# A change to a kernel

A Trainium2 kernel in raw Bass. Each change is traced through the code before it is run; then its result is given, and at the end why.

## The inputs

From the reference program:

~~~python
D_MODEL = 1024
BATCH = 1
SEQ = 1024
DEPTH = 2
N_MIXERS = 3
POOL_WINDOWS = (2, 4, 8, 16)
POOL_GROUPS = len(POOL_WINDOWS)
POOL_GROUP_DIM = D_MODEL // POOL_GROUPS
SGU_CHUNK = 128
SGU_WIDTH = D_MODEL
SGU_HEAD_DIM = 128
SGU_HEADS = SGU_WIDTH // SGU_HEAD_DIM
MLA_HEADS = 16
MLA_Q_LORA = 256
MLA_KV_LORA = 128
MLA_NOPE = 128
MLA_ROPE = 64
MLA_V = 128
ROPE_THETA = 10000.0
Q_BLOCK = 128
D_FF = 4 * D_MODEL
RMS_EPS = 1e-6
LN_EPS = 1e-5
MAX_POS_OFFSET = 4096
N_POOL_LAYERS = len(range(0, DEPTH, N_MIXERS))
N_SGU_LAYERS = len(range(1, DEPTH, N_MIXERS))
N_MLA_LAYERS = len(range(2, DEPTH, N_MIXERS))
DEPTH_2 = 1
GRID_W = 64
HEAD_DIM = 64
D_MIX = D_MODEL
A_HEADS = 8
A_KV_HEADS = 2
B_HEADS = 8
A_WIDTH = A_HEADS * HEAD_DIM
A_KV_WIDTH = A_KV_HEADS * HEAD_DIM
B_WIDTH = B_HEADS * HEAD_DIM
SPLITS = (A_WIDTH, A_KV_WIDTH, A_KV_WIDTH, A_WIDTH, B_WIDTH, B_WIDTH, B_WIDTH, B_WIDTH)
D_IN = sum(SPLITS)
AXIS_DIM = HEAD_DIM // 2
ROPE_PAIRS = AXIS_DIM // 2
def setup_inputs(seed=0):
    out = dict(first_inputs(seed))
    for name, value in second_inputs(seed + 1).items():
        if name != "x":
            out[name + "_2"] = value
    return out
def setup_inputs(seed=0):
    import zlib
    import numpy as np
    out = dict(_drawn_inputs(seed))
    spreads = {}
    factors = {'sgu_ln_g': 4.222,
     'sgu_ln_b': 8.0,
     'sgu_b_s': 2.808,
     'norm_gain_2': 8.0,
     'q_norm_a_2': 8.0,
     'k_norm_a_2': 8.0,
     'na_rpb_2': 35.89,
     'final_norm_gain_2': 7.776}
    for name, (base, spread) in spreads.items():
        noise = np.random.default_rng([zlib.crc32(name.encode()), seed]).standard_normal(out[name].shape)
        drawn = base * np.exp(spread * noise) if base else spread * noise
        out[name] = __import__('jax').numpy.asarray(drawn.astype(out[name].dtype))
    for name, factor in factors.items():
        out[name] = (out[name] * factor).astype(out[name].dtype)
    return out
~~~

## The kernel

This version passes the check below. Parts that the changes do not touch are left out, as marked.

~~~python
import concourse.bass as bass
import numpy as np
from concourse import mybir
F32 = mybir.dt.float32
F32R = mybir.dt.float32r
ALU = mybir.AluOpType
ACT = mybir.ActivationFunctionType
AX_X = mybir.AxisListType.X
P = 128
S = 1024
D = 1024
KT = D // P
NH = 2
H = S // NH
# ... lines 15 to 22 left out
WINDOWS = (2, 4, 8, 16)
# ... lines 24 to 94 left out
def build(nc, x_in, cols_in, const_in, ada_w, pool_w, sgu_in, sgu_ws, sgu_bs, sgu_out, w1, w2,
          rope_in, mask_in, w_in2, rpb, w_out2, out):
    top = [(nc.sbuf_base + 31) // 32 * 32]
    def sb(name, shape, dt=F32, at=None):
        size = 4 * int(np.prod(shape[1:]))
        where = top[0] if at is None else at
        if at is None:
            top[0] += (size + 31) // 32 * 32
        assert where + size <= nc.sbuf_usable_end, name
        return nc.alloc_sbuf_tensor_at(name, shape, dt, offset=where)
    cols = sb("cols", [P, NCOLS])
    const = sb("const", [P, NCONST])
    ones = sb("ones", [P, P])
# ... lines 108 to 114 left out
    std1 = sb("std1", [P, NH, 4])
    both = sb("both", [P, 4])
# ... lines 117 to 120 left out
    X = sb("X", [P, KT, S])
    h_at = top[0]
# ... lines 123 to 125 left out
    MB = sb("MB", [P, 2, FT, NH, 2 * H], F32R)
# ... lines 127 to 129 left out
    t_at = top[0]
# ... lines 131 to 133 left out
    NB = sb("NB", [P, 4, H], at=t_at)
    SUM = sb("SUM", [P, H])
    acc_at = top[0] = t_at + 16 * S
# ... lines 137 to 140 left out
    T3 = sb("T3", [P, 2, KH2, H], F32R, at=t_at)
# ... lines 142 to 152 left out
    Vhi = sb("Vhi", [P, 2, KT, P], F32R, at=t_at)
    Vlo = sb("Vlo", [P, 2, KT, P], F32R, at=t_at + 4 * 2 * S)
# ... lines 155 to 159 left out
    bstat = sb("bstat", [P, KT, 2, 6], at=t_at)
    mv = sb("mv", [P, KT, 2])
    vstd = sb("vstd", [P, KT])
# ... lines 163 to 169 stand in the diff
    PG = sb("PG", [P, KT, S], at=h_at)
    PF = sb("PF", [P, 16], at=m_at + 4 * H + 24 * (PAD + S) )
    acc2 = sb("acc2", [P, D], at=m_at + 28 * S)
# ... lines 173 to 185 left out
    squared = [sb(f"TB{i}", [P, H], at=t_at + at * S) for i, at in enumerate((4, 6, 10, 12))]
# ... lines 187 to 189 left out
    COS = sb("COS", [P, 2, H], at=t_at)
    RF = sb("RF", [P, 2, H], at=x_at + 16 * S)
    HR = sb("HR", [P, 2, 8])
    HX = sb("HX", [P, 4, P], at=t_at + 8 * S)
    VF = sb("VF", [P, NH, H], at=x_at + 26 * S)
# ... lines 195 to 204 left out
    SC = sb("biased", [P, 2, NI], at=t_at + 8 * S)
    PE_ = sb("probs", [P, 2, S], at=t_at)
# ... lines 207 to 210 left out
    PTh = sb("PTh", [P, 2, QT, H], F32R, at=h_at)
    PTl = sb("PTl", [P, 2, QT, H], F32R, at=h_at + 4 * KT * S)
# ... lines 213 to 215 left out
    hidden = nc.dram_tensor("hidden", (F // P, NH, P, 2 * H), F32).ap()
    PS_ALL = nc.alloc_psum_tensor("banks", [P, 8, H], F32)
    A, Dn, B6, B7 = PS_ALL[:, 0:2, :], PS_ALL[:, 2:6, :], PS_ALL[:, 6, :], PS_ALL[:, 7, :]
# ... lines 219 to 225 left out
    def half(hf):
        return slice(hf * H, (hf + 1) * H)
    def value_bank(c, t):
        return PS_ALL[:, ((0, 1, 3, 4, 5, 6, 7, 2), (0, 1, 3, 4, 5, 2, 0, 1))[c][t], :]
    def normed_tile(which, n):
        return X[:, n % KT, half(n // KT)] if which in (1, 3) else NB[:, n % 4, :]
# ... lines 232 to 244 left out
        kk, hf = {"B11": (k, 0), "B21": (KH2 + k, 0), "B22": (KH2 + k, 1), "T4": (k, 1)}[name]
        return Hhi[:, kk, half(hf)], Hlo[:, kk, half(hf)]
    def operand_at(base, q):
        slot, at = (base, q) if q < 4 else (1 - base, q - 4)
# ... lines 249 to 261 left out
        kk, hf = {"T1": (k, 0), "T3": (k, 1), "T2": (KH2 + k, 1), "T4": (KH2 + k, 0)}[name]
        return X[:, kk, half(hf)]
    def sum_shift(l, name, k):
        at = 3 * KT + KH2 + k
# ... lines 266 to 268 left out
    def stats(hf):
        return (B6, A[:, 1, :])[hf]
# ... lines 271 to 311 left out
    tb_ready = sem("tb_ready")
    ta_ready = sem("ta_ready")
    hi_done, lo_done = sem("hi_done"), sem("lo_done")
    sq_done, sum_done, stat_done = sem("square_done"), sem("sum_done"), sem("stat_done")
# ... lines 316 to 319 left out
    rstd_own, rstd_ready = sem("rstd_own"), sem("rstd_ready")
    x_sum, x_std, x_rstd = sem("x_sum"), sem("x_std"), sem("x_rstd")
    row_ready, row_copied = sem("row_ready"), sem("row_copied")
    x_paired, x_spread = sem("x_paired"), sem("x_spread")
# ... lines 324 to 331 left out
    x_home = [sem(f"x_home{hf}") for hf in range(NH)]
# ... lines 333 to 360 left out
    m_loaded = [[sem(f"m_loaded{par}{hf}") for hf in range(NH)] for par in range(2)]
# ... lines 362 to 390 left out
    def walk(eng, parts):
        do = {**dict.fromkeys(STEPS, nothing), **parts}
        T = Tally()
# ... lines 394 to 419 left out
        def norm(which, order="down"):
# ... lines 421 to 428 left out
        T.add(q=KT)
        do["pool"](T)
        T.add(u=21, ada=8, mod=4, w=2, c=1, b=16, g=1, d=16)
# ... lines 432 to 512 left out
        T.add(sp=1)
# ... lines 514 to 516 left out
        T.add(sp=1)
# ... lines 518 to 520 left out
        T.add(a=1)
        split(src_values(1, 0))
        do["values"](T, 0, range(1, 8))
        T.add(a=7)
        split(src_values(1, 1))
        do["values"](T, 1, range(5))
        T.add(a=5)
        split(src_in(sgu_in, 0))
        do["values"](T, 1, range(5, 8))
        T.add(a=3, c=4)
# ... lines 531 to 541 left out
        T.add(h=2 * KT)
# ... lines 543 to 545 left out
        T.add(sp=1)
# ... lines 547 to 549 left out
        T.add(sp=1)
        norm(4)
        ahead = [src_in(w_in2, c) for c in range(1, 13)] + [src_in(w_out2, c) for c in range(4)]
        for T.lead in range(2):
            do["ahead"](T, ahead[T.lead])
        T.lead = 2
# ... lines 556 to 560 left out
        T.add(c=-1)
        do["v_a"](T)
        T.add(a=2, c=1)
        step("silu", nxt(3), dict(a=4), 0)
        stores("vals", 0, P, P)
        T.add(d=8, o=8, ol=8)
# ... lines 567 to 594 left out
        T.add(x=2 * KT, d=16, h=2 * KT)
# ... lines 596 to 598 left out
    def load_head(eng, T, kind, i, e, what, ahead=0):
# ... lines 600 to 625 left out
    with block:
        @block.sync
        def _(sync):
# ... lines 629 to 635 left out
            def opening(T):
                for k in range(KT):
                    sync.dma_start(X[:, k, :], x_in[k * P:(k + 1) * P, :]).then_inc(x_loaded[k], 16)
                sync.dma_start(const[:], const_in).then_inc(const_loaded, 16)
# ... lines 640 to 650 left out
            def store_row(k, done):
                sync.wait_ge(d_free, done)
                sync.dma_start(x_saved[k * P:(k + 1) * P, :], X[:, k, :]).then_inc(x_stored, 16)
# ... lines 654 to 668 left out
            def reload_row(k):
                sync.dma_start(X[:, k, :], x_saved[k * P:(k + 1) * P, :]).then_inc(x_again[k], 16)
# ... lines 671 to 704 left out
            def spill(T):
                for k in range(KT):
                    sync.wait_ge(d_free, T("d", KT + k + 1 - 16))
                    sync.dma_start(x_saved[k * P:(k + 1) * P, :], X[:, k, :]).then_inc(x_stored, 16)
# ... lines 709 to 713 left out
            def split_x(T, hf):
                sync.wait_ge(x_stored, 16 * KT * T("sp"))
                for n, k in enumerate(LAST_SPLIT):
                    sync.wait_ge(lo_done, T("h", hf * KT + n + 1))
                    sync.dma_start(X[:, k, half(hf)], x_saved[k * P:(k + 1) * P, half(hf)]).then_inc(x_home[hf], 16)
            def project(T, j, gate, first, then=None):
                if first:
                    sync.wait_ge(x_stored, 16 * KT * T("sp"))
                    for k in range(KT):
                        sync.wait_ge(lo_done, T("h", k + 1 - KT))
                        sync.dma_start(X[:, k, :], x_saved[k * P:(k + 1) * P, :]).then_inc(x_back_first if k < FT else x_back, 16)
# ... lines 725 to 778 left out
            def attend(T, kind, i, before, last):
# ... lines 780 to 784 left out
                if not (last and kind == "B"):
# ... lines 786 to 805 left out
            def finish(T):
                for hf in range(NH):
                    for k in range(KT):
                        reach(sync, x_scaled, T("x", KT * hf + k + 1 - 16))
                        sync.dma_start(out[k * P:(k + 1) * P, half(hf)], X[:, k, half(hf)]).then_inc(out_done, 16)
                sync.wait_ge(out_done, 16 * KT * NH)
            walk(sync, dict(start=start, ahead=load, ada=lambda T, l, cc, q: load(T, src_ada(l, cc, q)),
                            split=load, opening=opening, pool=pool, spill=spill, fetch=fetch, first_tile=first_tile, fast=fast,
                            values=values, gates=gates,
                            split_x=split_x, project=project, spatial=spatial, rotation=rotation, finish=finish,
                            heads=heads, silu=silu, vals=vals, plain=plain, attend_start=attend_start, attend=attend))
        @block.gpsimd
        def _(pool):
            def start(T):
                nc.gpsimd.memset(ones[:], 1.0).then_inc(set_ready, 1)
# ... lines 821 to 823 left out
                nc.gpsimd.memset(PH[:, :, 0:PAD], 0.0).then_inc(set_ready, 1)
                nc.gpsimd.memset(PS[:, :, 0:PAD], 0.0).then_inc(set_ready, 1)
                pool.wait_ge(set_ready, 6)
                for g in range(4):
                    reach(pool, own_window, g)
                    a, b = (ones[:, 0:1], ones[:, 1:2]) if g == 0 else (window[:, g - 1:g], window[:, g - 1:g])
                    nc.gpsimd.tensor_tensor(window[:, g:g + 1], a, b, ALU.add).then_inc(own_window, 1)
            def add_squares(T, order, i):
# ... lines 832 to 835 left out
                pool.wait_ge(sq_done, T("q", i + 1))
                if k > 1:
                    last = max(n for n in range(i) if tile(order, n)[0] == hf)
                    pool.wait_ge(sum_done, T("s", adds(order, last)))
                else:
                    reach(pool, stat_done, T("st", 2 * hf if order == "down" else 0))
                first = SQ[:, (i - 1) % 2, :] if k == 1 else acc_sum[:]
                nc.gpsimd.tensor_tensor(acc_sum[:], first, SQ[:, i % 2, :], ALU.add).then_inc(sum_done, 1)
            def constant_term():
# ... lines 845 to 848 left out
                nc.gpsimd.tensor_tensor(window[:], window[:], ones[:, 0:4], ALU.subtract).then_inc(own_window, 1)
                pool.wait_ge(own_window, 6)
                pool.wait_ge(mod_done, 1)
                nc.gpsimd.tensor_tensor(shift[:].rearrange("p (g d) -> p g d", d=2),
# ... lines 853 to 863 stand in the diff
                    squares_of(T, j)
            def squares_of(T, j):
                for i in range(4 * j, 4 * j + 4):
                    add_squares(T, "pooled", i)
            def down(T, gate, l, c, then=None):
                if then not in (None, 4):
                    for i in range(2 * KT):
                        add_squares(T, "down", i)
            def right_sum(T, l, name, k):
                if name == "T1":
                    pool.wait_ge(lo_done, T("h"))
                    a, b = X[:, k, half(1)], X[:, k, half(0)]
                elif name == "T3":
                    pool.wait_ge(tb_ready, T("b", KH2 + k + 1 - KT))
                    pool.wait_ge(lo_done, T("h", k + 1 - KT))
                    a, b = X[:, KH2 + k, half(1)], X[:, k, half(1)]
                elif name == "T2":
                    pool.wait_ge(lo_done, T("h", KH2 + k + 1 - KT))
                    pool.wait_ge(sums_made, 16 * l + k + 1)
                    a, b = X[:, KH2 + k, half(1)], X[:, k, half(0)]
                else:
                    pool.wait_ge(lo_done, T("h", KH2 + k + 1 - 2 * KT))
                    pool.wait_ge(sums_made, 16 * l + 2 * KH2 + k + 1)
                    a, b = X[:, KH2 + k, half(0)], X[:, KH2 + k, half(1)]
                nc.gpsimd.tensor_tensor(sum_place(name, k), a, b, ALU.subtract).then_inc(sums_made, 1)
            def combine(T, l, name):
# ... lines 890 to 893 left out
            def project(T, j, gate, first, then=None):
                for i in range(4 * j, 4 * j + 4):
                    add_squares(T, "project", i)
            def last(T):
                for i in range(2 * KT):
                    add_squares(T, "down", i)
# ... lines 900 to 936 left out
            def gated(T, g, tile):
# ... lines 938 to 941 left out
                dst = X[part, bass.ds(tile, 1), half(hf)].rearrange("p a n -> p (a n)")
                nc.gpsimd.tensor_tensor(dst, OS[part, g % 2, :], dst, ALU.mult).then_inc(mixed_done, 1)
            def attend(T, kind, i, before, last):
                for u in range(PAIR):
# ... lines 946 to 955 left out
                    if (kind == "B") != last and u in (13, 14, 15):
# ... lines 957 to 963 left out
            def attend_end(T):
# ... lines 965 to 967 left out
                gated(T, -3, KT - 1)
                pool.wait_ge(mixed_done, T("vg", -2))
                scale(T, -1, "B")
# ... lines 971 to 977 stand in the diff
        def _(act):
            def start(T):
                act.wait_ge(cols_loaded, 16)
# ... lines 981 to 988 left out
            def square(T, order, i, dual=False, flip=0):
# ... lines 990 to 993 left out
                elif dual:
                    act.wait_ge(stat_done, T("st", i - 1))
                else:
                    last_hf, last_k = tile(order, i - 2)
                    if last_k >= summed(order):
                        act.wait_ge(stat_done, T("st", 3 * last_hf + last_k - 4 if order == "pooled" else 2 * last_hf + 2))
                    else:
                        act.wait_ge(sum_done, T("s", adds(order, i - 1 if last_k == 0 else i - 2)))
                nc.scalar.activation(SQ[:, i % 2, :], X[:, k ^ flip, half(hf)], ACT.Square).then_inc(sq_done, 1)
            def deviation(T, order, hf, dual=False):
                act.wait_ge(set_ready, 6)
                act.wait_ge(stat_done, T("st", complete(order, hf) if dual else (3 if order == "pooled" else 2) * (hf + 1)))
                reach(act, rstd_own, T("n", hf))
                if dual:
                    nc.scalar.activation(std1[:, hf, :], pair_of(hf, 0), ACT.Sqrt, scale=1.0 / D,
                                         bias=epsc[:, 0:1]).then_inc(std1_ready, 1)
                    act.wait_ge(both_ready, hf + 1)
                source = both[:] if dual else stats(hf)[:, 0:4]
                nc.scalar.activation(std[:], source, ACT.Sqrt, scale=1.0 / D,
                                     bias=epsc[:, 2:3] if dual else epsc[:, 0:1]).then_inc(std_ready, 1)
            def norm_hi(T, which, n):
                hf, k = n // KT, n % KT
                shift = 0.0 if which == 4 else mod[:, which // 2, (which % 2) * 3 * KT + k:(which % 2) * 3 * KT + k + 1]
                act.wait_ge(tb_ready, T("b", n + 1))
                nc.scalar.activation(Hhi[:, k, half(hf)], normed_tile(which, n), ACT.Identity, bias=shift).then_inc(hi_done, 1)
            def completed(T, order, i, at, then):
                act.wait_ge(d_free, at)
                square(T, order, i, then == 4, 6 if then == 1 else 0)
                if order == "down":
                    if i == 10:
                        deviation(T, order, 0, then == 4)
                    if i >= 14:
                        norm_hi(T, then, i - 14)
            def opening(T):
                act.wait_ge(set_ready, 6)
# ... lines 1029 to 1039 stand in the diff
                copy_row(1)
            def copy_row(cc):
                act.wait_ge(row_ready, cc + 1)
                act.wait_ge(unit_done, 4 * cc + 4)
# ... lines 1044 to 1046 left out
            def scaled(n):
                k = pooled_tile(n)
                act.wait_ge(po_ready, n + 1)
                nc.scalar.activation(PG[:, k, :], PO[:, k, :], ACT.Identity, scale=gain[:, 0, k:k + 1],
# ... lines 1051 to 1056 stand in the diff
                copy_row(2)
                for n in range(5, KT):
                    scaled(n)
                squares_of(T, 0)
# ... lines 1061 to 1065 left out
                    nc.scalar.activation(Whi[:, 1, at], stage[:, 20 % STAGES, at], ACT.Copy).then_inc(w_hi, 1)
                squares_of(T, 2)
                squares_of(T, 3)
# ... lines 1069 to 1078 stand in the diff
                    norm_hi(T, which, n)
            def down(T, gate, l, c, then=None):
                if then is not None:
                    for i in range(2 * KT):
                        completed(T, "down", i, T("d", i + 1), then)
# ... lines 1084 to 1086 left out
                if c + 2 < CHUNKS:
                    for hf in range(NH):
                        act.wait_ge(d_ready, T("d", KT * (hf + 1)))
                        nc.scalar.dma_start(*hidden_tiles(c + 2, hf)).then_inc(m_loaded[c % 2][hf], 16)
            def project(T, j, gate, first, then=None):
# ... lines 1092 to 1094 left out
                if then is not None:
                    for i in range(4):
                        completed(T, "project", 4 * j + i, T("d", i + 1), then)
            def combine(T, l, name):
# ... lines 1099 to 1107 left out
            def first_tile(T, l, i):
# ... lines 1109 to 1114 left out
                nc.scalar.activation(full, full, ACT.Square).then_inc(f_square, 1)
# ... lines 1116 to 1129 left out
            def hidden_hi(T, g, n):
# ... lines 1131 to 1141 left out
                nc.scalar.activation(full, full, ACT.Square).then_inc(m_square, 1)
# ... lines 1143 to 1145 left out
            def fast(T, l, p, base, unit, last):
# ... lines 1147 to 1179 left out
            def gates(T, j):
                for hf in range(NH):
                    for f in range(FT):
# ... lines 1183 to 1187 left out
                        nc.scalar.activation(X[:, j * FT + f, half(hf)], A[:, i % 2, :], ACT.Gelu).then_inc(a_free, 1)
# ... lines 1189 to 1203 left out
            def resplit(T):
                act.wait_ge(a_ready, T("a"))
                for hf in range(NH):
                    for k in range(KT):
                        act.wait_ge(d_free, T("d", 4 * (k // 2) + 2 * (k % 2) + hf + 1 - 2 * KT))
                        nc.scalar.activation(Hhi[:, k, half(hf)], X[:, k, half(hf)], ACT.Copy).then_inc(hi_done, 1)
            def upper(hf, ks):
                for k in ks:
                    nc.scalar.activation(Hhi[:, k, half(hf)], X[:, k, half(hf)], ACT.Copy).then_inc(hi_done, 1)
# ... lines 1213 to 1225 left out
            def last(T):
# ... lines 1227 to 1238 left out
            def heads(T, what, j, nf):
                for i in range(2 * nf):
# ... lines 1241 to 1250 left out
                    nc.scalar.activation(squared[r % len(squared)][:], head_bank(r), ACT.Square).then_inc(a_free, 1)
# ... lines 1252 to 1284 left out
            def silu(T, j):
                for i in range(4):
# ... lines 1287 to 1290 left out
                    nc.scalar.activation(X[:, j * FT + f, half(hf)], A[:, i % 2, :], ACT.Silu).then_inc(a_free, 1)
# ... lines 1292 to 1336 left out
            walk(act, dict(start=start, prepare=prepare, v_a=v_a, split=split, fetched_split=split, opening=opening,
                           norm=norm, pool=pool, down=down, values=values, gates=gates,
                           combine=combine, first_tile=first_tile, ops=ops, fast=fast,
                           normalise_v=normalise_v, resplit=resplit, project=project, heads=heads,
                           split_x=split_x, last_unit=last_unit, last=last, vals=vals, silu=silu, plain=plain, attend=attend, attend_end=attend_end))
        @block.vector
        def _(dve):
            own = [0]
            def chained(instruction):
                own[0] += 1
                instruction.then_inc(dve_own, 1)
                dve.wait_ge(dve_own, own[0])
# ... lines 1349 to 1377 left out
            def weights_lo(T, u, w, first, after):
# ... lines 1379 to 1381 left out
                ins = nc.vector.tensor_tensor(Wlo[:, w % 2, at], stage[:, u % STAGES, at],
                                              Whi[:, w % 2, at].bitcast(F32), ALU.subtract)
# ... lines 1384 to 1398 left out
            def invert(T, hf, dual=False):
                if dual:
                    dve.wait_ge(stat_done, T("st", complete("down", hf)))
# ... lines 1402 to 1407 left out
                    nc.vector.tensor_tensor(both[:], both[:], pair_of(hf, 1), ALU.add) \
                        .then_inc(both_ready, 1)
                dve.wait_ge(std_ready, T("n", hf + 1))
# ... lines 1411 to 1416 stand in the diff
                    nc.vector.reciprocal(std1[:, hf, :], std1[:, hf, :]).then_inc(x_rstd, 1)
            def normed(n):
                k = pooled_tile(n)
                for hf, bank in enumerate((B7, B6)):
                    dve.wait_ge(x_spread, hf + 1)
                    if n >= 2:
                        reach(dve, po_ready, n - 1)
                    nc.vector.scalar_tensor_tensor(out=PH[:, n % 2, PAD + hf * H:PAD + (hf + 1) * H],
                                                   in0=X[:, k, half(hf)], scalar=0.5 if k < 2 else 1.0, in1=bank,
                                                   op0=ALU.mult, op1=ALU.mult).then_inc(tb_ready, 1)
            def pooled_pair(n):
                k, x = pooled_tile(n), PH[:, n % 2]
                dve.wait_ge(tb_ready, 2 * n + 2)
                nc.vector.tensor_tensor(PO[:, k, 1:S], x[:, PAD:PAD + S - 1], x[:, PAD + 1:PAD + S], ALU.subtract)
                nc.vector.tensor_tensor(PO[:, k, 0:1], x[:, PAD:PAD + 1], x[:, PAD:PAD + 1],
# ... lines 1432 to 1444 stand in the diff
                chained(nc.vector.tensor_tensor(PF[:], last[:, PAD:PAD + 16],
                                                con("invc")[:, group * 16:(group + 1) * 16], ALU.mult))
                nc.vector.tensor_tensor(PO[:, k, 0:16], PF[:], PH[:, n % 2, PAD:PAD + 16],
                                        ALU.subtract).then_inc(po_ready, 1)
# ... lines 1449 to 1452 left out
                    ins = nc.vector.tensor_tensor(mod[:, 0, at], mod_columns(cc), col("ada_b0")[:, at], ALU.add)
                ins.then_inc(mod_done, 1)
            def pool(T):
# ... lines 1456 to 1469 stand in the diff
                    T.add(u=1, ada=1)
                first_mods(2, 2)
                dve.wait_ge(mod_done, 2)
                chained(nc.vector.tensor_tensor(pg[:], mod[:, 0, 2 * KT:3 * KT], col("pool_scale"), ALU.mult))
# ... lines 1474 to 1484 left out
                nc.vector.tensor_tensor(Wlo[:, 1, :], stage[:, 20 % STAGES, :], Whi[:, 1, :].bitcast(F32),
                                        ALU.subtract).then_inc(unit_done, 1)
# ... lines 1487 to 1489 left out
            def add_pooled(j):
                for i in range(4 * j, 4 * j + 4):
                    hf, k = i % 4 // 2, KT - 2 - 2 * j + i % 2
                    dve.wait_ge(d_ready, i + 1)
                    nc.vector.scalar_tensor_tensor(out=X[:, k, half(hf)], in0=pooled_bank(i),
                                                   scalar=pg[:, k:k + 1], in1=X[:, k, half(hf)],
                                                   op0=ALU.mult, op1=ALU.add).then_inc(d_free, 1)
            def split_lo(T, i, out_lo, out_hi):
                dve.wait_ge(hi_done, T("h", i + 1))
                nc.vector.tensor_tensor(out_lo, TA[:, i % 2, :], out_hi.bitcast(F32),
                                        ALU.subtract).then_inc(lo_done, 1)
            def norm_scaled(T, which, n):
# ... lines 1502 to 1507 left out
                elif n == 0:
                    dve.wait_ge(x_stored, 16 * KT * T("sp"))
                nc.vector.scalar_tensor_tensor(out=normed_tile(which, n), in0=X[:, k, half(hf)],
                                               scalar=gain[:, which, k:k + 1], in1=(B7, Dn[:, 0, :])[hf],
                                               op0=ALU.mult, op1=ALU.mult).then_inc(tb_ready, 1)
            def norm_lo(T, which, n):
# ... lines 1514 to 1516 left out
                nc.vector.scalar_tensor_tensor(out=Hlo[:, k, half(hf)], in0=normed_tile(which, n), scalar=shift,
                                               in1=Hhi[:, k, half(hf)].bitcast(F32), op0=ALU.add,
                                               op1=ALU.subtract).then_inc(lo_done, 1)
# ... lines 1520 to 1528 left out
            def norm(T, which, order):
                begun = 3 if order == "down" else 0
                if not begun:
                    make_gain(T, which)
                    at = 3 * KT
                    nc.vector.tensor_tensor(shift_gap[:], mod[:, which // 2, at + KH2:at + KT], mod[:, which // 2, at:at + KH2],
                                            ALU.subtract).then_inc(gap_ready, 1)
# ... lines 1536 to 1543 left out
            def combine(T, l, name):
                for k in range(KH2 if name in SUMS else 0):
# ... lines 1546 to 1550 left out
                    nc.vector.scalar_tensor_tensor(out=lo, in0=sum_place(name, k), scalar=sum_shift(l, name, k),
                                                   in1=hi.bitcast(F32), op0=ALU.add, op1=ALU.subtract).then_inc(sums_lo, 1)
            def first_tile(T, l, i):
                full, slot = first_places(i)
                dve.wait_ge(f_hi, 8 * l + i + 1)
                nc.vector.tensor_tensor(slot[:, 1, :], full, slot[:, 0, :].bitcast(F32), ALU.subtract).then_inc(f_lo, 1)
            def operand_lo(T, g, base, q):
                hi, lo = operand_at(base, q)
                dve.wait_ge(op_hi, 7 * g + q + 1)
                nc.vector.tensor_tensor(columns_of(lo), operand_source(T.n["u"] % STAGES, q), columns_of(hi).bitcast(F32),
                                        ALU.subtract).then_inc(unit_done if q == 6 else op_lo, 1)
# ... lines 1562 to 1593 left out
            def hidden_lo(g, n):
                b = BLOCKS[n][0]
                dve.wait_ge(m_hi, 4 * g + n + 1)
                nc.vector.tensor_tensor(m_slot[b][:, 1, :], m_full[b][:], m_slot[b][:, 0, :].bitcast(F32),
                                        ALU.subtract).then_inc(m_lo, 1)
# ... lines 1599 to 1654 left out
            def down(T, gate, l, c, then=None):
# ... lines 1656 to 1680 left out
            def prepare(T, j):
                for h in range(2):
                    dve.wait_ge(hi_done, T("h", 2 * h + 1))
                    nc.vector.tensor_tensor(WSlo[:, h, :], ws[:, 2 * j + h, :], WShi[:, h, :].bitcast(F32),
                                            ALU.subtract).then_inc(lo_done, 1)
                    dve.wait_ge(hi_done, T("h", 2 * h + 2))
                    nc.vector.tensor_tensor(Vlo[:, h], V[:, :, (2 * j + h) * P:(2 * j + h + 1) * P],
                                            Vhi[:, h].bitcast(F32), ALU.subtract).then_inc(lo_done, 1)
# ... lines 1689 to 1710 left out
            def lower_half(T, hf, k):
                dve.wait_ge(hi_done, T("h", hf * KT + k + 1))
                nc.vector.tensor_tensor(Hlo[:, k, half(hf)], X[:, k, half(hf)],
                                        Hhi[:, k, half(hf)].bitcast(F32), ALU.subtract).then_inc(lo_done, 1)
            def lower(T, hf, first, after):
                for n in range(first, after):
                    k = LAST_SPLIT[n]
                    dve.wait_ge(hi_done, T("h", hf * KT + n + 1))
                    nc.vector.tensor_tensor(Hlo[:, k, half(hf)], X[:, k, half(hf)],
                                            Hhi[:, k, half(hf)].bitcast(F32), ALU.subtract).then_inc(lo_done, 1)
# ... lines 1721 to 1726 left out
            def last_unit(T, c):
                hi, lo = last_weights(c)
                dve.wait_ge(w_hi, T("w", 1))
                nc.vector.tensor_tensor(lo, stage[:, T.n["u"] % STAGES, :], hi.bitcast(F32),
                                        ALU.subtract).then_inc(unit_done, 1)
            def last(T):
# ... lines 1733 to 1760 left out
            def project(T, j, gate, first, then=None):
# ... lines 1762 to 1765 left out
                for i in range(4):
                    hf, k = i // 2, FT * j + i % 2
                    dve.wait_ge(d_ready, T("d", i + 1))
                    nc.vector.scalar_tensor_tensor(out=X[:, k, half(hf)], in0=Dn[:, i, :], scalar=gate[:, k:k + 1],
                                                   in1=X[:, k, half(hf)], op0=ALU.mult, op1=ALU.add).then_inc(d_free, 1)
# ... lines 1771 to 1808 left out
            def head_rope(T, r, hf, i):
                if r >= 0:
# ... lines 1811 to 1817 left out
                    nc.vector.tensor_tensor(OL[:, slot, :], RF[:, r % 2, :], OH[:, slot, :].bitcast(F32),
                                            ALU.subtract).then_inc(out_lo, 1)
            def plain(T, what, head):
                for i in range(4):
                    slot = (T.n["o"] + i) % SLOTS
                    dve.wait_ge(out_hi, T("o", i + 1))
                    nc.vector.scalar_tensor_tensor(out=OL[:, slot, :], in0=Dn[:, i, :],
                                                   scalar=HD ** -0.5 if what == "q" else 1.0,
                                                   in1=OH[:, slot, :].bitcast(F32), op0=ALU.mult,
                                                   op1=ALU.subtract).then_inc(d_free, 1)
# ... lines 1828 to 1831 left out
            def vals(T, head, at, n):
                for i in range(QT):
                    slot = (T.n["o"] + i) % SLOTS
                    dve.wait_ge(out_hi, T("o", i + 1))
                    nc.vector.tensor_tensor(OL[:, slot, 0:n], Dn[:, i % 4, 0:n], OH[:, slot, 0:n].bitcast(F32),
                                            ALU.subtract).then_inc(d_free, 1)
# ... lines 1838 to 1864 left out
            def probs_lo(T, u, kind):
                for g, first, m in banks(width(kind, u)):
                    dve.wait_ge(th_done, T("v2", 2 * u + g + 1))
                    nc.vector.tensor_tensor(probs_t(PTl, u, kind, first, m),
                                            TP[:, g, 0:m * P].rearrange("p (k q) -> p k q", q=P),
                                            probs_t(PTh, u, kind, first, m).bitcast(F32), ALU.subtract).then_inc(tl_done, 1)
# ... lines 1871 to 1900 left out
            walk(dve, dict(start=start, prepare=prepare, ada=ada, fetched_ada=ada, mods=mods, weights_lo=weights_lo,
                           opening=opening, norm=norm, pool=pool, down=down, values=values,
                           combine=combine, first_tile=first_tile, ops=ops, fast=fast,
# ... lines 1904 to 1908 left out
        def _(pe):
# ... lines 1910 to 1921 left out
            def mods(T, l, cc, total=None):
# ... lines 1923 to 1926 left out
                for j in range(KT):
                    ins = nc.tensor.matmul(sums_of[:, j:j + 1], (ada_total(l, cc) if total is None else total)[:, j * P:(j + 1) * P],
                                           ones[:, 0:1], start=True, stop=True)
                ins.then_inc(ada_sum, 1)
            def stat(T, hf, squares, start, stop, weights=None):
                rhs = ones[:, 0:1] if weights is None else weights
                n = rhs.shape[-1]
                for t in range(4):
                    ins = nc.tensor.matmul(stats(hf)[:, n * t:n * t + n], squares[:, t * P:(t + 1) * P], rhs,
# ... lines 1936 to 1940 left out
            def eighth(T, order, hf):
                i = complete(order, hf) - 1
                pe.wait_ge(sq_done, T("q", i + 1))
                stat(T, hf, SQ[:, i % 2, :], False, True)
            def both_stats(T, i):
                hf, k = tile("down", i)
                pe.wait_ge(sq_done, T("q", i + 1))
                pe.wait_ge(g_sq_ready, 2)
                stat(T, hf, SQ[:, i % 2, :], k == 0, k == KT - 1, g_sq[:, k, :])
            def spread(T, hf, bank):
                pe.wait_ge(rstd_own, T("n", hf + 1))
                if T.n["n"] == 0:
                    pe.wait_ge(const_loaded, 16)
                along_columns(bank).then_inc(rstd_ready, 1)
# ... lines 1955 to 1959 left out
            def completed(T, i, then):
# ... lines 1961 to 1965 left out
                elif i == 9:
                    first_seven(T, "down", 0)
                elif i == 10:
                    eighth(T, "down", 0)
                if i == 12:
                    reach(pe, tb_ready, T("b"))
                    spread(T, 0, B7)
# ... lines 1973 to 1987 left out
            def turn_rows(cc):
                pe.wait_ge(row_copied, 2 * cc + 2)
                row = rows[0:1, cc] if cc < 2 else row2[0:1, 0]
                for j in range(KT):
                    ins = nc.tensor.matmul(mod_columns(cc)[:, j:j + 1], row[:, j * P:(j + 1) * P], ones[0:1, 0:1],
# ... lines 1993 to 2006 stand in the diff
                    for t in range(4):
                        ins = nc.tensor.matmul(bank[:, t * P:(t + 1) * P], std1[:, hf, t:t + 1].broadcast_to([P, P]),
                                               con("ident"), start=True, stop=True)
                    ins.then_inc(x_spread, 1)
                for u in range(9):
                    ada_rows(u)
                turn_rows(0)
                turn_rows(1).then_inc(ada_sum, 1)
            def norm(T, which, order):
                if which == 4:
# ... lines 2017 to 2027 stand in the diff
                    spread(T, 1, Dn[:, 0, :])
            def pool_group(T, j):
                g = 3 - j
                for i in range(4):
                    hf, d, n = i // 2, i % 2, 4 * j + i
                    reach(pe, d_free, n - 6 if n < 12 else n - 4)
                    if n == 4:
                        pe.wait_ge(tb_ready, 2 * KT)
                    for kk in range(2):
                        pe.wait_ge(pooled_g, 2 * j + kk + 1)
                        w = (2 * g + kk) * 2 * P + d * P
# ... lines 2039 to 2047 stand in the diff
            def pool(T):
                for u in (9, 10, 11):
                    ada_rows(u)
# ... lines 2051 to 2056 left out
                mods(T, 0, 3)
                T.add(u=-16, mod=-2)
                pool_group(T, 2)
                pool_group(T, 3)
# ... lines 2061 to 2067 stand in the diff
                    for f in range(FT):
                        reach(pe, a_free, T("a", hf * FT + f - A_BANKS + 1))
                        for k in range(KT):
                            tile_of_up(T, up_bank(hf * FT + f), hf, f, k)
# ... lines 2072 to 2076 left out
            def first_up(T, l, unit):
                pe.wait_ge(unit_done, T("uc"))
                if unit == 0:
                    for hf in range(NH):
# ... lines 2081 to 2088 left out
            def fast(T, l, p, base, unit, last):
# ... lines 2090 to 2116 left out
            def down(T, gate, l, c, then=None):
# ... lines 2118 to 2121 left out
                for hf in range(NH):
# ... lines 2123 to 2134 left out
            def spatial(T):
                pe.wait_ge(ws_masked, KT)
                pe.wait_ge(a_free, T("a", -8))
                for g, bank in enumerate((B6, B7)):
# ... lines 2139 to 2157 left out
            def value_part(T, c, kh, tokens, slot, k_first=False):
                ks = range(4 * kh, 4 * kh + 4)
                for t, k in [(t, k) for k in ks for t in tokens] if k_first else [(t, k) for t in tokens for k in ks]:
                    if k == 0:
                        if c == 0 and t == 6:
                            pe.wait_ge(tb_ready, T("b", -KT))
                        if c == 0 and t == 7:
                            pe.wait_ge(tb_ready, T("b"))
# ... lines 2166 to 2185 left out
            def project(T, j, gate, first, then=None):
# ... lines 2187 to 2213 left out
            def last(T):
# ... lines 2215 to 2270 left out
            def head_sum(T, r):
                if r >= 0:
                    pe.wait_ge(a_free, r + 1 + T.n["a"] - T.n["r"])
                    if r == 0:
                        pe.wait_ge(tb_ready, T("b"))
# ... lines 2276 to 2288 left out
            def rotate(r):
                if r >= 0:
                    pe.wait_ge(qn_done, r + 1)
                    reach(pe, rf_done, r)
                    nc.tensor.matmul(B7, con("rot"), QN[:, r % 2, :], start=True, stop=True).then_inc(rot_ready, 1)
# ... lines 2294 to 2397 left out
            walk(pe, dict(start=start, v_a=v_a, ada=ada, mods=mods, opening=opening, norm=norm,
                          pool=pool, down=down, spatial=spatial, values=values, gates=up, mix=mix,
                          first_up=first_up, fast=fast,
                          project=project, last=last, heads=heads, vals=vals,
# ... lines 2402 to 2433 left out
    both = np.concatenate([full.reshape(P, -1), inner.reshape(P, -1)], axis=1)
# ... lines 2435 to 2468 left out
~~~

## The check

Each version is built for the chip and then run in the instruction-level simulator with its race detector on. The run must end, and the outputs must be finite and agree with the reference within bounds. A version can fail by a data race, a semaphore race, a deadlock, NaN or inf, wrong values, a read of memory that it has not written, or a refusal by the build. The simulator fills memory that was never written with NaN and refuses most reads of bytes that still belong to an earlier tile. The race detector takes semaphore waits and drains, with what follows from them, as order. Queue order serves between TensorE's matmuls and transposes, except in the row-tile case below; on another engine it does not order a compute instruction's write after an earlier compute instruction's read, whatever the distance. It also counts as data races, when nothing orders them, two engines on one PSUM bank and 32-partition quadrant, reads included; two matmuls from different row tiles of one tiling mode into one bank and quadrant; and two Pool instructions in which different Q7 cores both read or both write the same 16 partitions, the cores being counted from each operand's start partition. A wait on an engine's compute instruction covers its earlier compute instructions. Most reads of SBUF or PSUM bytes last written under another tensor's name are refused, padding included.

## Change 1, to the kernel above

~~~diff
--- before.py
+++ after.py
@@ -163,7 +163,7 @@
     vrs = sb("vrs", [P, KT])
     PW = sb("PW", [P, UNIT], at=m_at + 32 * S)
     PO = sb("PO", [P, KT, S], at=h_at + 4 * KT * S)
-    XSQ = sb("XSQ", [P, 4, S], at=t_at)
+    XSQ = sb("XSQ", [P, KT, S], at=h_at)
     PAD = 16
     PH = sb("PH", [P, 2, PAD + S], at=m_at + 4 * H)
     PS = sb("PS", [P, 2, PAD + S], at=m_at + 4 * H + 8 * (PAD + S))
@@ -853,11 +853,6 @@
                                         mod[:, 0, 0:KT].rearrange("p (g d) -> p g d", d=2),
                                         window[:].rearrange("p (g d) -> p g d", d=1).broadcast_to([P, 4, 2]),
                                         ALU.mult).then_inc(shift_ready, 1)
-            def opening(T):
-                for m in range(4):
-                    pool.wait_ge(sq_done, 2 * m + 2)
-                    at = 2 * m % 4
-                    nc.gpsimd.tensor_tensor(XSQ[:, at, :], XSQ[:, at, :], XSQ[:, at + 1, :], ALU.add).then_inc(x_paired, 1)
             def pool_step(T):
                 constant_term()
                 for j in range(4):
@@ -971,7 +966,7 @@
                 pool.wait_ge(probs_scaled, T("v"))
                 gated(T, -2, KT - 1)
                 gated(T, -1, KT - 1)
-            walk(pool, dict(start=start, opening=opening, pool=pool_step, down=down, combine=combine,
+            walk(pool, dict(start=start, pool=pool_step, down=down, combine=combine,
                             spatial=spatial, project=project, heads=heads, attend=attend,
                             attend_end=attend_end, last=last))
         @block.scalar
@@ -1029,11 +1024,9 @@
                 nc.scalar.activation(root[:], epsc[:, 0:1], ACT.Sqrt)
                 for k in range(KT):
                     act.wait_ge(x_loaded[k], 16)
-                    if k >= 4:
-                        act.wait_ge(x_sum, 2 * (k // 2) - 2)
-                    nc.scalar.activation(XSQ[:, k % 4, :], X[:, k, :], ACT.Square).then_inc(sq_done, 1)
+                    nc.scalar.activation(XSQ[:, k, :], X[:, k, :], ACT.Square).then_inc(sq_done, 1)
                 for hf in range(NH):
-                    act.wait_ge(x_sum, 7 + hf)
+                    act.wait_ge(x_sum, hf + 1)
                     nc.scalar.activation(std1[:, hf, :], stats(hf)[:, 0:4], ACT.Sqrt, scale=1.0 / D,
                                          bias=epsc[:, 0:1]).then_inc(x_std, 1)
                 copy_row(0)
@@ -1051,6 +1044,7 @@
                                      bias=shift[:, k:k + 1]).then_inc(pooled_g, 1)
             def pool(T):
                 act.wait_ge(gain_ready, 1)
+                act.wait_ge(x_sum, NH)
                 act.wait_ge(shift_ready, 1)
                 for n in range(5):
                     scaled(n)
@@ -1069,10 +1063,12 @@
             def squares_of(T, j):
                 for i in range(4 * j, 4 * j + 4):
                     completed(T, "pooled", i, i + 1, 1)
+                    if i == 14:
+                        deviation(T, "pooled", 0)
             def norm(T, which, order):
-                if order != "down":
+                if order == "project":
                     deviation(T, order, 0)
-                else:
+                elif order == "down":
                     norm_hi(T, which, 2)
                 deviation(T, order, 1, which == 4)
                 for n in range(3 if order == "down" else 0, 2 * KT):
@@ -1411,6 +1407,13 @@
                 reach(dve, rstd_ready, T("n", hf))
                 nc.vector.reciprocal(rstd[:], std[:]).then_inc(rstd_own, 1)
             def opening(T):
+                for k in range(1, KT - 1):
+                    dve.wait_ge(sq_done, k + 1)
+                    chained(nc.vector.tensor_tensor(XSQ[:, 0, :], XSQ[:, 0, :], XSQ[:, k, :], ALU.add))
+                dve.wait_ge(sq_done, KT)
+                for hf in range(NH):
+                    nc.vector.tensor_tensor(XSQ[:, 0, half(hf)], XSQ[:, 0, half(hf)], XSQ[:, KT - 1, half(hf)],
+                                            ALU.add).then_inc(x_paired, 1)
                 dve.wait_ge(const_loaded, 16)
                 for hf in range(NH):
                     dve.wait_ge(x_std, hf + 1)
@@ -1432,13 +1435,12 @@
                                         ALU.subtract).then_inc(po_ready, 1)
             def pooled(n):
                 k = pooled_tile(n)
-                group, last, reach_back = k // 2, PH[:, n % 2, :], 1
+                group, last = k // 2, PS[:, n % 2, :]
                 dve.wait_ge(set_ready, 6)
                 dve.wait_ge(tb_ready, 2 * n + 2)
-                for j in range(group + 1):
-                    chained(nc.vector.tensor_tensor(PS[:, j % 2, PAD:], last[:, PAD:],
-                                                    last[:, PAD - reach_back:PAD + S - reach_back], ALU.add))
-                    last, reach_back = PS[:, j % 2, :], 2 * reach_back
+                back = WINDOWS[group]
+                chained(nc.vector.tensor_tensor_scan(last[:, PAD:], PH[:, n % 2, PAD:],
+                                                     PH[:, n % 2, PAD - back:PAD + S - back], 0.0, ALU.add, ALU.subtract))
                 chained(nc.vector.scalar_tensor_tensor(out=PO[:, k, :], in0=last[:, PAD:],
                                                        scalar=1.0 / WINDOWS[group], in1=PH[:, n % 2, PAD:],
                                                        op0=ALU.mult, op1=ALU.subtract))
@@ -1456,14 +1458,14 @@
                 for n in range(6):
                     normed(n)
                     pooled(n)
-                    if n == 4:
+                for n in (6, 7):
+                    normed(n)
+                    pooled_pair(n)
+                    if n == 6:
                         first_mods(1, 0, 1)
                         T.add(mod=1)
                         make_gain(T, 0)
                         T.add(mod=-1)
-                for n in (6, 7):
-                    normed(n)
-                    pooled_pair(n)
                 T.add(u=12)
                 for q in range(4):
                     ada(T, 0, 3, q, acc)
@@ -1993,14 +1995,13 @@
                                            start=True, stop=True)
                 return ins
             def opening(T):
-                for m in range(4):
-                    pe.wait_ge(x_paired, m + 1)
-                    for hf in range(NH):
-                        for t in range(4):
-                            at = hf * H + t * P
-                            ins = nc.tensor.matmul(stats(hf)[:, t:t + 1], XSQ[:, 2 * m % 4, at:at + P], ones[:, 0:1],
-                                                   start=m == t == 0, stop=m == t == 3)
-                        ins.then_inc(x_sum, 1)
+                for hf in range(NH):
+                    pe.wait_ge(x_paired, hf + 1)
+                    for t in range(4):
+                        at = hf * H + t * P
+                        ins = nc.tensor.matmul(stats(hf)[:, t:t + 1], XSQ[:, 0, at:at + P], ones[:, 0:1],
+                                               start=t == 0, stop=t == 3)
+                    ins.then_inc(x_sum, 1)
                 pe.wait_ge(const_loaded, 16)
                 for hf, bank in enumerate((B7, B6)):
                     pe.wait_ge(x_rstd, hf + 1)
@@ -2017,11 +2018,13 @@
                     both_stats(T, 14)
                     both_stats(T, 15)
                 elif order == "pooled":
-                    pooled_stats(T, 1)
+                    pooled_seven(T, 1)
+                    pe.wait_ge(tb_ready, T("b"))
+                    spread(T, 0, B7)
+                    pooled_last(T, 1)
                 else:
                     first_seven(T, order, 1)
                     eighth(T, order, 1)
-                if order != "down":
                     pe.wait_ge(tb_ready, T("b"))
                     spread(T, 0, B7)
                 if which != 4:
@@ -2039,9 +2042,10 @@
                         ins = nc.tensor.matmul(pooled_bank(n), PW[:, w:w + P], PG[:, 2 * g + kk, half(hf)],
                                                start=kk == 0, stop=kk == 1)
                     ins.then_inc(d_ready, 1)
-            def pooled_stats(T, hf):
+            def pooled_seven(T, hf):
                 pe.wait_ge(sum_done, T("s", adds("pooled", 9 + 2 * hf)))
                 stat(T, hf, sums("pooled", hf), True, False)
+            def pooled_last(T, hf):
                 for i in (12 + 2 * hf, 13 + 2 * hf):
                     pe.wait_ge(sq_done, T("q", i + 1))
                     stat(T, hf, SQ[:, i % 2, :], False, i % 2 == 1)
@@ -2061,7 +2065,8 @@
                 T.add(u=20, mod=3)
                 mods(T, 0, 4, acc2)
                 T.add(u=-20, mod=-3)
-                pooled_stats(T, 0)
+                pooled_seven(T, 0)
+                pooled_last(T, 0)
             def up(T, par):
                 pe.wait_ge(unit_done, T("uc"))
                 for hf in range(NH):
~~~

### Trace

1. The diff, in order.
   - XSQ grows from `[P, 4, S]` at `t_at` to `[P, KT, S]` at `h_at`.
   - Pool loses `opening`, with its `sq_done` waits and `x_paired` increments.
   - ACT opening writes XSQ slot k without a ring wait, and the `x_sum` waits become 1 and 2.
   - ACT pool waits `x_sum >= 2`.
   - `deviation(T, "pooled", 0)` moves from norm to after square 14.
   - DVE opening sums the eight slots and increments `x_paired`.
   - `pooled` uses one scan into `PS[:, n % 2]`.
   - `first_mods(1, 0, 1)` and `make_gain(T, 0)` move from n=4 to n=6.
   - PE opening reads XSQ slot 0 only.
   - PE norm places `spread(T, 0, B7)` between `pooled_seven(T, 1)` and `pooled_last(T, 1)`.

2. Where does XSQ now lie? It takes 4*8*1024 = 32768 bytes from `h_at`. PO starts at `h_at + 4 * KT * S`, exactly at its end, so the DVE writes of PO miss it. PG occupies the same bytes. ACT writes PG in `scaled`, after `act.wait_ge(x_sum, NH)`. `x_sum` 2 follows the PE reads of slot 0, which follow `x_paired` 2, which covers all DVE reads of slots 1..7. The old bytes are closed off from PG. Other early residents of the H area would be in left-out lines. PG names all its own bytes before PE reads them, each behind `pooled_g`.

3. DVE sum by hand.
   - k=1 waits `sq_done` 2, which covers slots 0 and 1, and is chained.
   - k=4 waits 5.
   - k=6 waits 7.
   - The two half adds then wait 8 and read slot 7. The preceding add was chained, so slot 0 is settled.
   - ACT writes each slot once, so no slot is rewritten while DVE reads it.
   - Both halves increment `x_paired` from one engine, giving 1 and 2.

4. Removing the Pool block removes something else: `x_paired` came from Pool, so PE's wait on it also covered Pool's `memset(ones[:], 1.0)`. Does PE still have that order before it uses `ones[:, 0:1]`? ACT opening begins with `act.wait_ge(set_ready, 6)`, the full count that Pool itself waits for. Then come `sq_done`, DVE and `x_paired`. The transitive chain keeps the order.

5. PE opening. For hf=0, four matmuls go into B6 columns 0..3, with start on t=0 only. The Trainium skill's PSUM page says that start clears the bank's bits over the written quadrants, so t=1..3 overwrite. hf=1 does the same in A bank 1. ACT reads B6 at `x_sum` 1 while PE writes A bank 1, a different bank. PE next writes B7 after `x_rstd` 1, and B6 after `x_rstd` 2, behind both ACT reads. No bank meets two engines here, and the counts end at 2 on both sides.

6. The scan. With state starting at 0, the step is (PH[i] + state) - PH[i - back].
   - Group 3: back=16, and data1 starts at PAD-16=0, inside the tile. The first 16 subtrahends are the zeroed pad, covered by `set_ready` 6.
   - The state after i is the sum of i-15..i.
   - Group 1: back=4. The old loop ran group+1 doublings, that is 4 and 16 for these groups, so the window matches.
   - All three operands are [P, 1024] fp32 in SBUF at partition 0, so the two inputs share a quadrant.
   - Rounding drift over 1024 fp32 adds and subtracts is around 1e-6 relative, small beside ordinary bounds.

7. PS reuse: n=0 writes slot 0 and n=2 writes it again. The readers for n=0 are the chained `scalar_tensor_tensor` and the chained PF product, so both are waited for. The scan is also chained before its readers. PH slot reuse keeps `reach(dve, po_ready, n - 1)`, and the last PH reader carries `po_ready`. This place is sound.

8. Could moving `make_gain` make a cycle? ACT pool waits `gain_ready` 1 before any `scaled`. DVE reaches the n=6 point after `normed(6)` and `pooled_pair(6)`. Those need `x_spread`, its own `tb_ready` and its own `po_ready` 5. PO has eight slots, so nothing waits on ACT. `first_mods(1, 0, 1)` needs the opening row turns, whose `row_copied` comes from ACT's opening, before pool. `copy_row(2)` and `turn_rows(2)` come after ACT's first five `scaled` calls, so they now follow the later gain. `first_mods(2, 2)` remains later on DVE. There is no cycle in the printed waits. The waits of `ada_rows` are left out.

9. Early deviation. i=12,13 are hf 0 and i=14,15 are hf 1. Square 14 waits for slot 0's reader, count 2. Then `deviation` waits `stat_done` 3, which PE reaches in `pooled_last(T, 0)` from squares 12 and 13 only. Square 15 waits 3 too. ACT thus needs nothing from squares it has not issued. The tally add after pool touches neither `st` nor `n`, and `reach(act, rstd_own, T("n", 0))` asks nothing new. Norm now runs deviation 0 only for "project", so `std_ready` still counts once per half.

10. PE norm order. Spread 0 needs `rstd_own` 1, from DVE invert 0, from `std_ready` 1, already issued before square 15. `pooled_last(T, 1)` then needs squares 14 and 15, which do not need spread. `stat_done` 6 releases deviation 1. DVE's invert 1 follows, and its `rstd` rewrite waits `rstd_ready` from spread 0. The `std` rewrite waits `rstd_own` 1. No cycle appears, though part of DVE norm is left out.

11. What did the old late spread protect? It followed square 15, hence `d_free` 16, hence every read of `pooled_bank`. Could B7 now be overwritten while `add_pooled` reads it? Invert 0 is in DVE's norm step, behind the pool step's adds, and the wait on its reciprocal covers earlier DVE instructions. This also closes. A bank 1 receives `pooled_seven(T, 1)` at the same point as before, and ACT's deviation 0 reads B6, not that bank.

12. A further exposure: `normed_tile(1, n)` is X in place. After spread 0, DVE may overwrite X half 0 while square 15 is pending. It reads half 1. Half 0 was read by squares up to 13, before `stat_done` 3. Half 1 tiles n>=8 use the second spread, behind deviation 1, which ACT issues after square 15. `x_stored` still guards the spill at n=0.

13. Weighing. Nothing printed shows a fault. The riskiest new access is the spread into B7 ahead of `pooled_last(T, 1)`, closed by `pe.wait_ge(rstd_own, T("n", hf + 1))` together with DVE's order of adds before invert. Remaining doubt lies in left-out residents of the H area and the scan's rounding. The forecast is that the version passes.

Verdict before the run: it passes the check (chance of passing: 84 in 100).

### Result

The version failed with a data race.

~~~text
PsumBankConflict: PSUM bank conflict (core 0): PE WRITE(banks) and the earlier DVE READ(banks) both use PSUM bank 7, partitions 0-31, and nothing orders them: the earlier instruction is DVE instruction #794 and engine PE is only synchronized with DVE instructions through #791.
Prior Instruction I-8398 : DVE TensorScalarPtr wait:S[lo_done]>=16 out=[dt.float32@NB_74_set+1536:[[2048, 128], [1, 512]]] in=[dt.float32@X_64_set+3072:[[8192, 128], [1, 512]], dt.float32@gain_56_set+19:[[40, 128], [1, 1]], dt.float32@banks_set+3584:[[4096, 128], [1, 512]]] op0=AluOpType.mult reverse0=False op1=AluOpType.mult reverse1=False apply_transpose=False is_tensor_scalar_addr=False is_scalar_tensor_tensor=True is_tensor_tensor_scan=False negate_second_output=False  update:S[tb_ready]++1
Current Instruction I-16083 :  PE Matmult wait:S[rstd_own]>=3 out=[dt.float32@banks_set+3584:[[4096, 128], [1, 128]]] in=[dt.float32@const_50_set:[[576, 128], [1, 128]], dt.float32@rstd_62_set:[[4, 128], [0, 128]]] start_tensor_calc=True stop_tensor_calc=True tile_size=(128, 128) tile_position=(0, 0) 
~~~

## Trying a fix

The message has a PE matmul writing bank 7 behind `rstd_own>=3`, while DVE #794 reads it; PE is ordered only through #791. The DVE output is NB slot 3 with gain column 19 = 2*8+3, so it is `norm_scaled` for norm 2, tile 3, half 0. Norm 2 runs in order "down": `completed` already issues `spread(T, 0, B7)` at i == 12. The change deleted `if order != "down":` in PE `norm` and put a spread in the `else` branch, which "down" also takes. Half 0 is thus spread again while DVE uses it, and `rstd_ready` would get an extra count. The repair must keep that wait and spread from "down" alone. Restoring the guard inside `else` does so and leaves the pooled order's early spread.

~~~diff
--- before.py
+++ after.py
@@ -2026,6 +2026,7 @@
                     first_seven(T, order, 1)
                     eighth(T, order, 1)
-                    pe.wait_ge(tb_ready, T("b"))
-                    spread(T, 0, B7)
+                    if order != "down":
+                        pe.wait_ge(tb_ready, T("b"))
+                        spread(T, 0, B7)
                 if which != 4:
                     spread(T, 1, Dn[:, 0, :])
~~~

With the guard, "down" norms spread half 0 once, in `completed`; "project" keeps its spread after `eighth`, and "pooled" keeps the new early one. The `rstd_ready` counts return to one per half. Norm 4 takes its own branch and is untouched. The run had already passed the pooled norm and the opening without a race, so what remains is a later hidden fault or rounding of the scan under the large gains. Passing is likely. Chance of passing: 93 in 100.

The patched version passed the check.

The run confirms that the race came from the spread in the "down" path, and that the rest of the change passes with it; the patched version was not run on a chip. The patch cures the fault: the second write of bank 7 is no longer issued, so no order is added. It gives up nothing of the change, since the pooled order keeps its early spread. No other printed place needs the same mend.

## Why change 1 failed

Deciding rule, from the check: two engines on one PSUM bank and quadrant need an order, reads included. In a "down" norm no wait orders a second spread of half 0 behind all the DVE reads of the first: the message names #794, while PE is synchronized only through #791. Before the change `if order != "down":` protected those reads, because no second spread was issued. By the Trainium skill's PSUM page, an overlapping PE write and VectorE read of a bank and quadrant raises a hardware error, and the reader mostly gets wrong data, so a chip is exposed too; not run.

The trace in hindsight. Step 10 is incomplete. It follows "Spread 0 needs `rstd_own` 1" for the pooled norm alone, and step 1 records only the spread's new place between the pooled calls, not the removed `if order != "down":`. Neither asked which orders reach the final `else:`.

The printed code answers that, so "Nothing printed shows a fault" in step 13 was false. `def norm(which, order="down")` makes "down" the default, and the PE chain tests only `which == 4` and "pooled" before `else:`. Listing the spreads into B7 per order would have given two for a "down" norm with `which` 2, against one before.

Step 9 did sort the ACT side by order, yet step 10 did not repeat that for PE. Step 13 named a risky spread into B7, but on the pooled path, and closed it with `rstd_own`. On the "down" path that wait was already met when the first spread ran, and it orders none of the later DVE reads. The patched version passes with the pooled spread where the change put it, so the place that step 13 feared was not the fault.

To carry over. When a shared guard such as `if order != "down":` is folded into the branches of an `if`/`elif`/`else`, list every value that reaches each branch and count the issued instructions per value before and after, including those issued earlier by another function such as `completed`.
